# A change to a kernel

A Trainium2 kernel in raw Bass for eight cores. Each change is traced through the code before it is run; then its result is given, and at the end why.

## The inputs

From the reference program:

~~~python
D_MODEL = 1024
BATCH = 8
SEQ = 2048
DEPTH = 1
DEC_BATCH = 128
DEC_SEQ = 1
PAST_LEN = 16384
PAGE_SIZE = 128
POOL_WINDOWS = (2, 4, 8, 16)
N_POOL_GROUPS = len(POOL_WINDOWS)
POOL_WIDTH = D_MODEL // 2
POOL_GROUP = POOL_WIDTH // N_POOL_GROUPS
POOL_STATE = max(POOL_WINDOWS) - 1
GMLP_WIDTH = D_MODEL // 2
N_GMLP_GROUPS = 4
GMLP_GROUP = GMLP_WIDTH // N_GMLP_GROUPS
CHUNK = 128
D_FF = -(-8 * D_MODEL // (3 * 256)) * 256
IN_WIDTH = POOL_WIDTH + 2 * GMLP_WIDTH + 2 * D_MODEL
EPS = 1e-6
kernel_name = "pool_gmlp_gated_hybrid_step"
def setup_inputs(seed: int = 0) -> dict:
    key = jax.random.key(seed)
    ks = jax.random.split(key, 20)
    f32 = jnp.float32
    def nrm(k, shape, scale):
        return jax.random.normal(k, shape, f32) * scale
    def gain(k, shape):
        return 1.0 + 0.02 * jax.random.normal(k, shape, f32)
    return {
        "x_prompt": nrm(ks[0], (BATCH, SEQ, D_MODEL), 1.0),
        "x_sample": nrm(ks[1], (DEC_BATCH, DEC_SEQ, D_MODEL), 1.0),
        "state_pool": nrm(ks[2], (DEPTH, DEC_BATCH, POOL_STATE, POOL_WIDTH), 1.0),
        "w_in": nrm(ks[3], (DEPTH, D_MODEL, IN_WIDTH), D_MODEL ** -0.5),
        "g_mix": gain(ks[4], (DEPTH, D_MODEL)),
        "w_pool": nrm(ks[5], (DEPTH, N_POOL_GROUPS, POOL_GROUP, POOL_GROUP), POOL_GROUP ** -0.5),
        "s_pool": gain(ks[6], (DEPTH, POOL_WIDTH)),
        "w_s": nrm(ks[7], (DEPTH, N_GMLP_GROUPS, CHUNK, CHUNK), CHUNK ** -0.5),
        "b_s": gain(ks[8], (DEPTH, N_GMLP_GROUPS, CHUNK)),
        "g_v": gain(ks[9], (DEPTH, GMLP_WIDTH)),
        "w_pool_out": nrm(ks[10], (DEPTH, POOL_WIDTH, D_MODEL), POOL_WIDTH ** -0.5),
        "w_gmlp_out": nrm(ks[11], (DEPTH, GMLP_WIDTH, D_MODEL), GMLP_WIDTH ** -0.5),
        "w_out": nrm(ks[12], (DEPTH, D_MODEL, D_MODEL), D_MODEL ** -0.5),
        "g_ffn": gain(ks[13], (DEPTH, D_MODEL)),
        "w_gate": nrm(ks[14], (DEPTH, D_MODEL, D_FF), D_MODEL ** -0.5),
        "w_up": nrm(ks[15], (DEPTH, D_MODEL, D_FF), D_MODEL ** -0.5),
        "w_down": nrm(ks[16], (DEPTH, D_FF, D_MODEL), D_FF ** -0.5),
        "g_final": gain(ks[17], (D_MODEL,)),
    }
~~~

## The kernel

This version passes the check below. Parts that the changes do not touch are left out, as marked.

~~~python
import numpy as np
from contextlib import ExitStack
import concourse.bass as bass
import concourse.mybir as mybir
from concourse.bass_utils import run_bass_kernel_spmd
F32 = mybir.dt.float32
BF16 = mybir.dt.bfloat16
AF = mybir.ActivationFunctionType
ALU = mybir.AluOpType
D = 1024
DFF = 2816
NF = DFF // 128
SEQ = 2048
NSMP = 16
NCORES = 8
TPS = 1024
NSUP = SEQ // TPS
TW = TPS + NSMP
EPS = 1e-6
NSLOT = 4
SLOT_ELEMS = 4096
NBANK = 8
ENGS = ('sp', 'pool', 'act', 'dve', 'pe')
class Prog:
    def __init__(self):
        self.streams = {e: [] for e in ENGS}
        self.seq = {e: 0 for e in ENGS}
        self.waited = {e: {} for e in ENGS}
        self.lw = {}
        self.rd = {}
        self.dcnt = {}
    def _deps(self, eng, reads, writes):
        deps = []
        for r in reads:
            t = self.lw.get(r)
            if t is not None:
                deps.append(t)
        for w in writes:
            t = self.lw.get(w)
            if t is not None:
                deps.append(t)
            deps.extend(self.rd.get(w, ()))
        need = {}
        for (sk, val, peng) in deps:
            if peng == 'pe' and eng == 'pe':
                continue
            if self.waited[eng].get(sk, 0) >= val:
                continue
            if need.get(sk, 0) < val:
                need[sk] = val
        for sk, val in need.items():
            self.waited[eng][sk] = val
        return list(need.items())
    def _commit(self, tok, reads, writes):
        for r in reads:
            self.rd.setdefault(r, []).append(tok)
        for w in writes:
            self.lw[w] = tok
            self.rd[w] = []
    def op(self, eng, fn, reads=(), writes=()):
        waits = self._deps(eng, reads, writes)
        self.seq[eng] += 1
        sk = 'E_' + eng
        tok = (sk, self.seq[eng], eng)
        self._commit(tok, reads, writes)
        self.streams[eng].append((waits, fn, sk, 1))
        return tok
    def dma(self, q, fn, sk, reads=(), writes=()):
        waits = self._deps(q, reads, writes)
        self.dcnt[sk] = self.dcnt.get(sk, 0) + 16
        tok = (sk, self.dcnt[sk], None)
        self._commit(tok, reads, writes)
        self.streams[q].append((waits, fn, sk, 16))
        return tok
    def wait_all(self, eng, sks):
        waits = [(sk, self.dcnt[sk]) for sk in sks if self.dcnt.get(sk, 0) > 0]
        self.streams[eng].append((waits, None, None, 0))
    def sem_keys(self):
        keys = ['E_' + e for e in ('pool', 'act', 'dve', 'pe')]
        keys += sorted(self.dcnt.keys())
        return keys
    def run(self, eng, e, sems):
        for (waits, fn, sk, inc) in self.streams[eng]:
            for (wk, val) in waits:
                e.wait_ge(sems[wk], val)
            if fn is None:
                continue
            ins = fn(e)
            ins.then_inc(sems[sk], inc)
def build_nc():
    nc = bass.Bass("TRN2", target_bir_lowering=False)
    def din(name, shape):
        return nc.dram_tensor(name, list(shape), F32, kind="ExternalInput").ap()
    def dout(name, shape):
        return nc.dram_tensor(name, list(shape), F32, kind="ExternalOutput").ap()
    xp = din("xp", [SEQ, D])
    xs = din("xs", [NSMP, D])
    st = din("st", [NSMP * 15, 512])
    w_in = din("w_in", [D, 3584])
    g_mix = din("g_mix", [1, D])
    w_pool = din("w_pool", [4, 128, 128])
    s_pool = din("s_pool", [1, 512])
    w_s = din("w_s", [4, 128, 128])
    b_s = din("b_s", [1, 512])
    g_v = din("g_v", [1, 512])
    w_po = din("w_po", [512, D])
    w_go = din("w_go", [512, D])
    w_out = din("w_out", [D, D])
    g_ffn = din("g_ffn", [1, D])
    w_gate = din("w_gate", [D, DFF])
    w_up = din("w_up", [D, DFF])
    w_down = din("w_down", [DFF, D])
    g_fin = din("g_fin", [1, D])
    c_ident = din("c_ident", [128, 128])
    c_mask = din("c_mask", [128, 128])
    c_invcnt = din("c_invcnt", [128, 64])
    c_sel = din("c_sel", [120, 128])
    yp = dout("yp", [SEQ, D])
    ys = dout("ys", [NSMP, D])
    npp = dout("npp", [15, 512])
    nps = dout("nps", [NSMP, 15, 512])
    nvs = dout("nvs", [NSMP, 512])
    win_v = w_in.rearrange("(k p) m -> p k m", p=128)
    wpo_v = w_po.rearrange("(k p) m -> p k m", p=128)
    wgo_v = w_go.rearrange("(k p) m -> p k m", p=128)
    wout_v = w_out.rearrange("(k p) m -> p k m", p=128)
    wgate_v = w_gate.rearrange("(k p) m -> p k m", p=128)
    wup_v = w_up.rearrange("(k p) m -> p k m", p=128)
    wdown_v = w_down.rearrange("(f p) m -> p f m", p=128)
    st3 = st.rearrange("(b k) c -> b k c", k=15)
    es = ExitStack()
    with es:
        def sb(name, shape, dt):
            return es.enter_context(nc.sbuf_tensor(name, list(shape), dt))
        def ps(name, shape, dt):
            return es.enter_context(nc.psum_tensor(name, list(shape), dt))
        xbuf = sb("xbuf", [128, 9, D], F32)
        hT = sb("hT", [128, 8, TW], BF16)
        ovl = sb("ovl", [128, 25408], BF16)
        AB = sb("AB", [128, 2, 16 + TPS], F32)
        shr = sb("shr", [128, 2 * (16 + TPS)], F32)
# ... lines 142 to 146 left out
        AB_RES = [('ab', a_, k_) for a_ in range(2) for k_ in ('h', 0, 1, 2)]
        SHR_RES = ['t1', 't2'] + [('gab', a_, b_) for a_ in range(2) for b_ in range(2)]
        xstage_res = [AB_RES, AB_RES, SHR_RES, SHR_RES]
        ring = sb("ring", [128, NSLOT, SLOT_ELEMS], BF16)
        gmix_rep = sb("gmix_rep", [128, D], F32)
        gffn_rep = sb("gffn_rep", [128, D], F32)
        gfin_rep = sb("gfin_rep", [128, D], F32)
        gv_rep = sb("gv_rep", [128, 512], F32)
        ident_f = sb("ident_f", [128, 128], F32)
        ident_b = sb("ident_b", [128, 128], BF16)
        mask_f = sb("mask_f", [128, 128], F32)
        invcnt = sb("invcnt", [128, 4, 16], F32)
        sel = sb("sel", [120, 2, 4, 16], F32)
        stb = sb("stb", [120, 2, 512], F32)
        spT = sb("spT", [128, 4], F32)
        w00rep = sb("w00rep", [128, 4], F32)
        b0rep = sb("b0rep", [128, 4], F32)
        wpool_b = sb("wpool_b", [128, 4, 128], BF16)
        ws_nat = sb("ws_nat", [128, 4, 128], BF16)
        wsT = sb("wsT", [128, 4, 128], BF16)
        bs_rep = sb("bs_rep", [128, 4, 128], BF16)
        mhalf = sb("mhalf", [128, 1], F32)
        NCOL = 96
        ss = sb("ss", [128, NCOL], F32)
        ms = sb("ms", [128, NCOL], F32)
        rs = sb("rs", [128, NCOL], F32)
        halo = sb("halo", [128, 4, 16], F32)
        aTs = sb("aTs", [128, 4, 16], F32)
        stmp = sb("stmp", [128, 16], F32)
        tmp16 = sb("tmp16", [128, 16], F32)
        hb = sb("hb", [128, 2, D], BF16)
        junk = sb("junk", [128, 2, D], BF16)
        ftmp = sb("ftmp", [128, 2, 512], F32)
        gab = shr[:, 0:2048].rearrange("p (a b c) -> p a b c", a=2, b=2)
        vout = sb("vout", [16, 512], F32)
        nppbuf = sb("nppbuf", [16, 512], F32)
        npsbuf = sb("npsbuf", [16, 512], F32)
        o = 0
        pooled = ovl[:, o:o + 4 * TW].rearrange("p (g t) -> p g t", g=4); o += 4 * TW
        paT = ovl[:, o:o + 4 * TW].rearrange("p (g t) -> p g t", g=4); o += 4 * TW
        vtok = ovl[:, o:o + 9 * 512].rearrange("p (n c) -> p n c", n=9); o += 9 * 512
        sgT = ovl[:, o:o + 4 * TW].rearrange("p (g t) -> p g t", g=4); o += 4 * TW
        mergedT = ovl[:, o:o + 8 * TW].rearrange("p (g t) -> p g t", g=8); o += 8 * TW
        assert o <= 25408
        actT = ovl[:, 0:NF * TW].rearrange("p (f t) -> p f t", f=NF)
        PS = [ps("ps%d" % i, [128, 512], F32) for i in range(NBANK)]
        PSB = [p[:, :].bitcast(BF16).rearrange("p (k t) -> p k t", k=8) for p in PS]
        P = Prog()
        state = {'bank': 0, 'col': 0, 'hb': 0, 'ft': 0, 'ga': 0, 'cp': 0, 'jk': 0, 'yb': 0}
        held = set()
        def bank():
            while True:
                b = state['bank']
                state['bank'] = (b + 1) % NBANK
                if b not in held:
                    return b
        def newcol():
            c = state['col']
            state['col'] += 1
            assert c < NCOL
            return c
        def nxt(key, n):
            v = state[key]
            state[key] = (v + 1) % n
            return v
        def slot_view(slot, off, k, m):
            return ring[:, slot, off:off + k * m].rearrange("p (k m) -> p k m", k=k)
        blocks = []
        carry = {}
        for s in range(NSUP):
            for cb in (2, 0, 1):
                blocks.append([(0, 8, 512, win_v[:, :, cb * 512:(cb + 1) * 512])])
            for q in range(4):
                blocks.append([(0, 8, 256, win_v[:, :, 1536 + q * 256:1536 + (q + 1) * 256]),
                               (2048, 8, 256, win_v[:, :, 2560 + q * 256:2560 + (q + 1) * 256])])
                blocks.append([(0, 4, 256, wpo_v[:, :, q * 256:(q + 1) * 256]),
                               (1024, 4, 256, wgo_v[:, :, q * 256:(q + 1) * 256])])
            for half in range(2):
                blocks.append([(0, 8, 512, wout_v[:, :, half * 512:(half + 1) * 512])])
            for j in range(NF // 2):
                blocks.append([(0, 8, 256, wgate_v[:, :, j * 256:(j + 1) * 256]),
                               (2048, 8, 256, wup_v[:, :, j * 256:(j + 1) * 256])])
            for (f0, nf) in ((0, 6), (6, 8), (14, 8)):
                for half in range(2):
                    blocks.append([(0, nf, 512, wdown_v[:, f0:f0 + nf, half * 512:(half + 1) * 512])])
        rstate = {'issued': 0, 'next': 0}
        def ring_issue(j):
            slot = j % NSLOT
            for pi, (off, k, m, src) in enumerate(blocks[j]):
                dst = slot_view(slot, off, k, m)
                P.dma('pool',
                      (lambda e, dst=dst, src=src: e.dma_start(out=dst, in_=src)),
                      'w%d' % slot, reads=(), writes=[('ring', slot, pi)])
            fin = ('w%d' % slot, P.dcnt['w%d' % slot], None)
            for pi in range(len(blocks[j])):
                P.lw[('ring', slot, pi)] = fin
            rstate['issued'] = j + 1
        def ring_next():
            j = rstate['next']
            rstate['next'] += 1
            assert j < rstate['issued']
            slot = j % NSLOT
            return j, slot, [('ring', slot, 0), ('ring', slot, 1)]
        def ring_release(j):
            if j + NSLOT < len(blocks):
                assert rstate['issued'] == j + NSLOT
                ring_issue(j + NSLOT)
        cres = []
        def cdma(q, dst, src, res, noncontig=False, own=None):
            def fn(e, dst=dst, src=src):
                if noncontig:
                    with nc.allow_non_contiguous_dma(reason="tiny constant"):
                        return e.dma_start(out=dst, in_=src)
                return e.dma_start(out=dst, in_=src)
            if own is not None:
                P.dma(q, fn, own, reads=(), writes=[res])
                return
            sk = {'sp': 'cst', 'act': 'csta', 'pool': 'cstp'}[q]
            P.dma(q, fn, sk, reads=(), writes=[res])
            cres.append((sk, res))
        def xload(sidx, slot):
            R = 128 if slot < 8 else NSMP
            src = xp[sidx * TPS + slot * 128:sidx * TPS + (slot + 1) * 128, :] if slot < 8 else xs[:, :]
            P.dma('sp', (lambda e: e.dma_start(out=xbuf[:R, slot, :], in_=src)),
                  'x%d' % slot, reads=(), writes=[('x', slot, 0), ('x', slot, 1)])
        cdma('act', gmix_rep[:, :], g_mix[0:1, :].partition_broadcast(128), 'gmix', own='c_gmix')
        for slot in range(4):
            xload(0, slot)
        cdma('pool', ident_b[:, :], c_ident[:, :], 'ident_b', own='c_idb')
        for slot in range(4, 9):
            xload(0, slot)
        cdma('act', ident_f[:, :], c_ident[:, :], 'ident_f')
        cdma('act', mask_f[:, :], c_mask[:, :], 'mask_f')
        cdma('act', invcnt[:, :, :], c_invcnt.rearrange("p (g t) -> p g t", g=4), 'invcnt')
        cdma('act', sel[:, :, :, :], c_sel.rearrange("p (h g t) -> p h g t", h=2, g=4), 'sel')
        cdma('act', stb[:, 0, :], st[0:120, :], 'stb')
        cdma('act', stb[:, 1, :], st[120:240, :], 'stb1')
        cdma('sp', spT[:, :], s_pool.rearrange("o (g p) -> p (o g)", p=128), 'spT', True)
        cdma('sp', gv_rep[:, :], g_v[0:1, :].partition_broadcast(128), 'gv')
        cdma('sp', w00rep[:, :], w_s[:, 0, 0:1].rearrange("g o -> o g").partition_broadcast(128), 'w00', True)
        cdma('sp', b0rep[:, :], b_s.rearrange("o (g i) -> o g i", g=4)[:, :, 0].partition_broadcast(128), 'b0', True)
        def late_pool_consts():
            cdma('pool', wpool_b[:, :, :], w_pool.rearrange("g c d -> c g d"), 'wpool', own='c_wpool')
            cdma('pool', ws_nat[:, :, :], w_s.rearrange("g i j -> i g j"), 'ws_nat', own='c_wsnat')
            cdma('pool', bs_rep[:, :, :].rearrange("p g i -> p (g i)"), b_s[0:1, :].partition_broadcast(128),
                 'bs_rep', own='c_bsrep')
            for j in range(1, NSLOT):
                ring_issue(j)
        cdma('sp', gffn_rep[:, :], g_ffn[0:1, :].partition_broadcast(128), 'gffn')
        cdma('sp', gfin_rep[:, :], g_fin[0:1, :].partition_broadcast(128), 'gfin')
        for (sk, res) in cres:
            P.lw[res] = (sk, P.dcnt[sk], None)
        ring_issue(0)
        P.dma('sp', lambda e: e.dma_start(out=nps[:, 0:14, :], in_=st3[:, 1:15, :]), 'omisc')
        P.op('dve', lambda e: e.memset(ss[:, :], 0.0), writes=[('ss', c) for c in range(NCOL)])
        P.op('dve', lambda e: e.memset(mhalf[:, :], -0.5), writes=['mhalf'])
        def mm_group(out, lhs_fn, rhs_fn, n):
            def fn(e):
                ins = None
                for i in range(n):
                    ins = e.matmul(out=out, lhsT=lhs_fn(i), rhs=rhs_fn(i), start=(i == 0), stop=(i == n - 1))
                return ins
            return fn
        def rstd_stages(src_ap, R, width, src_res):
            k = newcol()
            def st_sq():
                ji = nxt('jk', 2)
                P.op('act', lambda e: e.activation(out=junk[:R, ji, 0:width], in_=src_ap, func=AF.Square,
                                                   accum_out=ss[:R, k:k + 1]),
                     reads=list(src_res), writes=[('ss', k), ('junk', ji)])
            def st_rs():
                P.op('dve', lambda e: e.tensor_scalar(out=ms[:R, k:k + 1], in0=ss[:R, k:k + 1],
                                                      scalar1=1.0 / width, scalar2=EPS,
                                                      op0=ALU.mult, op1=ALU.add),
                     reads=[('ss', k)], writes=[('ms', k)])
                P.op('pool', lambda e: e.tensor_tensor(out=rs[:R, k:k + 1], in0=ms[:R, k:k + 1],
                                                       in1=mhalf[:R, 0:1], op=ALU.pow),
                     reads=[('ms', k), 'mhalf'], writes=[('rs', k)])
            return k, st_sq, st_rs
        def rstd_chain(src_ap, R, width, src_res):
            k, a, b = rstd_stages(src_ap, R, width, src_res)
            a()
            b()
            return k
        def norm_stages(slot, R, col0, grep, gres, copy_eng=None, src=None, src_res=None):
            xres = [('x', slot, 0), ('x', slot, 1)] if src_res is None else list(src_res)
            xsrc = xbuf[:R, slot, :] if src is None else src
            k, st_sq, st_rs = rstd_stages(xsrc, R, D, xres)
            box = {}
            def st_h():
                hi = nxt('hb', 2)
                box['hi'] = hi
                P.op('dve', lambda e: e.scalar_tensor_tensor(out=hb[:R, hi, :], in0=xsrc,
                                                             scalar=rs[:R, k:k + 1], in1=grep[:R, :],
                                                             op0=ALU.mult, op1=ALU.mult),
                     reads=xres + [('rs', k), gres], writes=[('hb', hi)])
            def st_tr():
                hi = box['hi']
                b = bank()
                def trf(e):
                    ins = None
                    for kc in range(8):
                        ins = e.transpose(out=PSB[b][:, kc, :R], in_=hb[:R, hi, kc * 128:(kc + 1) * 128],
                                          identity=ident_b[:R, :R])
                    return ins
                P.op('pe', trf, reads=[('hb', hi), 'ident_b'], writes=[('ps', b)])
                src = PSB[b][:, :, :R]
                dst = hT[:, :, col0:col0 + R]
                ce = copy_eng if copy_eng is not None else 'act'
                if ce == 'act':
                    P.op('act', lambda e: e.activation(out=dst, in_=src, func=AF.Copy),
                         writes=[('hT', slot, 0), ('hT', slot, 1), ('ps', b)])
                else:
                    P.op('dve', lambda e: e.tensor_copy(out=dst, in_=src),
                         writes=[('hT', slot, 0), ('hT', slot, 1), ('ps', b)])
            return [st_sq, st_rs, st_h, st_tr]
        def pipeline(steps, lags):
            n = len(steps)
            for i in range(n + max(lags)):
                for si in range(len(lags)):
                    t = i - lags[si]
                    if 0 <= t < n:
                        steps[t][si]()
        def hT_res(tl):
            r = []
            for t in tl:
                r += [('hT', t, 0), ('hT', t, 1)]
            return r
        def ws_prep():
            wb_ = bank()
            def ws_tr(e):
                ins = None
                for g in range(4):
                    ins = e.transpose(out=PSB[wb_][:, g, :], in_=ws_nat[:, g, :], identity=ident_b[:, :])
                return ins
            P.op('pe', ws_tr, reads=['ws_nat', 'ident_b'], writes=[('ps', wb_)])
            for g in range(4):
                P.op('dve', lambda e, g=g: e.tensor_tensor(out=wsT[:, g, :], in0=PSB[wb_][:, g, :], in1=mask_f[:, :],
                                                           op=ALU.mult),
                     reads=['mask_f'], writes=[('wsT', g), ('ps', wb_)])
        for s in range(NSUP):
# ... lines 388 to 396 left out
            wv = slot_view(cslot, 0, 8, 512)
            def c_tile(slot, R, col0, wv=wv, cres_=cres_):
                b = bank()
                P.op('pe', mm_group(PS[b][:R, :],
                                    lambda i, col0=col0, R=R: hT[:, i, col0:col0 + R],
                                    lambda i, wv=wv: wv[:, i, :], 8),
                     reads=cres_ + hT_res([slot]), writes=[('ps', b)])
                fi = nxt('ft', 2)
                P.op('act', lambda e, b=b, fi=fi, R=R: e.activation(out=ftmp[:R, fi, :], in_=PS[b][:R, :],
                                                                   func=AF.Gelu_apprx_tanh),
                     reads=[], writes=[('ftmp', fi), ('ps', b)])
                k = rstd_chain(ftmp[:R, fi, :], R, 512, [('ftmp', fi)])
                if slot < 8:
                    P.op('dve', lambda e, fi=fi, R=R, k=k, slot=slot: e.scalar_tensor_tensor(
                        out=vtok[:R, slot, :], in0=ftmp[:R, fi, :], scalar=rs[:R, k:k + 1], in1=gv_rep[:R, :],
                        op0=ALU.mult, op1=ALU.mult),
                         reads=[('ftmp', fi), ('rs', k), 'gv'], writes=[('vtok', slot)])
                else:
                    P.op('dve', lambda e, fi=fi, R=R, k=k: e.scalar_tensor_tensor(
                        out=vout[:R, :], in0=ftmp[:R, fi, :], scalar=rs[:R, k:k + 1], in1=gv_rep[:R, :],
                        op0=ALU.mult, op1=ALU.mult),
                         reads=[('ftmp', fi), ('rs', k), 'gv'], writes=['vout'])
                    P.op('dve', lambda e, R=R, slot=slot: e.tensor_copy(out=vtok[:R, slot, :], in_=vout[:R, :]),
                         reads=['vout'], writes=[('vtok', slot)])
                    P.dma('sp', lambda e: e.dma_start(out=nvs[:, :], in_=vout[:NSMP, :]), 'omisc', reads=['vout'])
            if s == 0:
                pipeline([norm_stages(slot, R, col0, gmix_rep, 'gmix') for (slot, R, col0) in tts],
                         [0, 1, 2, 3])
                late_pool_consts()
            if s == 0:
                for (slot, R, col0) in tts:
                    c_tile(slot, R, col0)
                ws_prep()
            else:
                nsd = carry['nsd45']
                for c_ in (0, 1):
                    c_tile(*tts[c_])
                for t_ in (6, 7):
                    nsd[t_][3]()
                for (slot, R, col0) in tts[2:]:
                    c_tile(slot, R, col0)
            ring_release(cj)
            bj, bslot, bres = ring_next()
            wv = slot_view(bslot, 0, 8, 512)
            b4_list = []
            deferred_ops = []
            npp_pending = []
            for g in range(4):
# ... lines 445 to 449 left out
                else:
                    P.op('dve', lambda e, ai=ai, g=g: e.tensor_copy(out=AB[:, ai, 0:16], in_=halo[:, g, :]),
                         reads=[('halo', g)], writes=[('ab', ai, 'h')])
                for ci, (c0, W, tl) in enumerate(nts):
                    b = bank()
                    P.op('pe', mm_group(PS[b][:, :W],
                                        lambda i, g=g, wv=wv: wv[:, i, g * 128:(g + 1) * 128],
                                        lambda i, c0=c0, W=W: hT[:, i, c0:c0 + W], 8),
                         reads=bres + hT_res(tl), writes=[('ps', b)])
                    Wp = min(W, TPS - c0)
                    P.op('act', lambda e, b=b, ai=ai, c0=c0, W=Wp: e.activation(
                        out=AB[:, ai, 16 + c0:16 + c0 + W], in_=PS[b][:, :W], func=AF.Copy),
                         reads=[], writes=[('ab', ai, ci), ('ps', b)])
                    if Wp < W:
                        P.op('act', lambda e, b=b, g=g, Wp=Wp, W=W: e.activation(
                            out=aTs[:, g, :], in_=PS[b][:, Wp:W], func=AF.Copy),
                             reads=[], writes=[('aTs', g), ('ps', b)])
                while npp_pending:
                    npp_pending.pop(0)()
                def pool_chain(g=g, w=w, ai=ai, abres=abres, defer=False):
                    def OP(*a_, **k_):
                        if defer:
                            deferred_ops.append(lambda: P.op(*a_, **k_))
                        else:
                            P.op(*a_, **k_)
                    L = TPS
                    A = AB[:, ai, :]
                    OP('dve', lambda e, A=A: e.tensor_tensor(out=t1[:, 1:16 + L], in0=A[:, 1:16 + L],
                                                               in1=A[:, 0:15 + L], op=ALU.add),
                         reads=abres, writes=['t1'])
                    if g >= 1:
                        OP('dve', lambda e: e.tensor_tensor(out=t2[:, 3:16 + L], in0=t1[:, 3:16 + L],
                                                              in1=t1[:, 1:14 + L], op=ALU.add),
                             reads=['t1'], writes=['t2'])
                    if g >= 2:
# ... lines 485 to 508 left out
                        def npp_ops(A=A, g=g, abres=abres):
                            b = bank()
                            P.op('pe', lambda e: e.transpose(out=PS[b][:15, 0:128], in_=A[:, L + 1:L + 16],
                                                             identity=ident_f[:, :]),
                                 reads=abres + ['ident_f'], writes=[('ps', b)])
                            P.op('act', lambda e: e.activation(out=nppbuf[:15, g * 128:(g + 1) * 128],
                                                               in_=PS[b][:15, 0:128], func=AF.Copy),
                                 reads=[], writes=[('nppbuf', g), ('ps', b)])
# ... lines 517 to 553 left out
                def atr(e, b=b):
                    ins = None
                    for g in range(4):
                        ins = e.transpose(out=PS[b][:NSMP, g * 128:(g + 1) * 128], in_=aTs[:, g, :],
                                          identity=ident_f[:, :])
                    return ins
# ... lines 560 to 581 left out
                    def spat(e, bS=bS, g=g, ptl=ptl):
                        ins = None
                        for j, tslot in enumerate(ptl):
                            ins = e.matmul(out=PS[bS][:, j * 128:(j + 1) * 128],
                                           lhsT=vtok[:, tslot, g * 128:(g + 1) * 128], rhs=wsT[:, g, :],
                                           start=True, stop=True)
                        return ins
# ... lines 589 to 622 left out
            for q in range(4):
# ... lines 624 to 629 left out
                for dl in range(2):
                    d = 2 * q + dl
                    for (c0, W, tl) in nts:
# ... lines 633 to 648 left out
                        P.op('pe', mm_group(PS[bP][:, :W],
                                            lambda i, dl=dl, pow_=pow_: pow_[:, i, dl * 128:(dl + 1) * 128],
                                            lambda i, c0=c0, W=W: paT[:, i, c0:c0 + W], 4),
                             reads=fres + [('paT', gg, c0) for gg in range(4)], writes=[('ps', bP)])
                        P.op('dve', lambda e, bP=bP, gi=gi, W=W: e.tensor_tensor(
                            out=gab[:, gi, 0, :W], in0=gab[:, gi, 0, :W], in1=PS[bP][:, :W], op=ALU.mult),
                             reads=[('gab', gi, 0)], writes=[('gab', gi, 0), ('ps', bP)])
                        P.op('pe', mm_group(PS[bQ][:, :W],
                                            lambda i, dl=dl, gow=gow: gow[:, i, dl * 128:(dl + 1) * 128],
                                            lambda i, c0=c0, W=W: sgT[:, i, c0:c0 + W], 4),
                             reads=fres + [('sgT', gg, c0) for gg in range(4)], writes=[('ps', bQ)])
                        P.op('dve', lambda e, bQ=bQ, gi=gi, W=W: e.tensor_tensor(
                            out=gab[:, gi, 1, :W], in0=gab[:, gi, 1, :W], in1=PS[bQ][:, :W], op=ALU.mult),
                             reads=[('gab', gi, 1)], writes=[('gab', gi, 1), ('ps', bQ)])
                        P.op('dve', lambda e, gi=gi, d=d, c0=c0, W=W: e.tensor_tensor(
                            out=mergedT[:, d, c0:c0 + W], in0=gab[:, gi, 0, :W], in1=gab[:, gi, 1, :W], op=ALU.add),
                             reads=[('gab', gi, 0), ('gab', gi, 1)], writes=[('mergedT', d, c0)])
                ring_release(ej)
                ring_release(fj)
            def h_mm(gw, uw, hres, fl, c0, W, tl):
                bG = bank(); bU = bank()
                P.op('pe', mm_group(PS[bG][:, :W],
                                    lambda i: gw[:, i, fl * 128:(fl + 1) * 128],
                                    lambda i: hT[:, i, c0:c0 + W], 8),
                     reads=hres + hT_res(tl), writes=[('ps', bG)])
                P.op('pe', mm_group(PS[bU][:, :W],
                                    lambda i: uw[:, i, fl * 128:(fl + 1) * 128],
                                    lambda i: hT[:, i, c0:c0 + W], 8),
                     reads=hres + hT_res(tl), writes=[('ps', bU)])
                return bG, bU
            def h_evac(f, c0, W, bG, bU):
                fi = nxt('ft', 2)
                P.op('act', lambda e: e.activation(out=ftmp[:, fi, :W], in_=PS[bG][:, :W], func=AF.Silu),
                     reads=[], writes=[('ftmp', fi), ('ps', bG)])
                P.op('dve', lambda e: e.tensor_tensor(
                    out=actT[:, f, c0:c0 + W], in0=ftmp[:, fi, :W], in1=PS[bU][:, :W], op=ALU.mult),
                     reads=[('ftmp', fi)], writes=[('actT', f, c0), ('ps', bU)])
# ... lines 686 to 694 left out
            for (slot, R, col0) in tts:
                def st_mm(slot=slot, R=R, col0=col0):
                    c0n = chunk_of[slot]
                    for half in range(2):
# ... lines 699 to 707 left out
                ns = norm_stages(slot, R, col0, gffn_rep, 'gffn', copy_eng='act')
                def st0(st_mm=st_mm, sq=ns[0]):
                    st_mm()
                    sq()
# ... lines 712 to 744 left out
            for bk, (f0, nf) in enumerate(fgroups[:2]):
                for half in range(2):
# ... lines 747 to 755 left out
                    for (slot, R, col0) in tts:
                        def st_mm(slot=slot, R=R, col0=col0, wv=wv, ires=ires, half=half, f0=f0, nf=nf):
                            c0n = chunk_of[slot]
                            b = bank()
# ... lines 760 to 788 left out
            for (slot, R, col0) in (tts[4:] + tts[:4]):
                def st_mm(slot=slot, R=R, col0=col0, f0=f0, nf=nf, wvs_=wvs_, iress=iress):
                    c0n = chunk_of[slot]
                    for half in range(2):
# ... lines 793 to 804 left out
                def st0(st_mm=st_mm, st_sq=st_sq):
                    st_mm()
                    st_sq()
# ... lines 808 to 845 left out
            ring_release(ij1)
        P.wait_all('sp', ['o0', 'o1', 'o2', 'o3', 'o4', 'omisc'])
        sems = {}
        for key in P.sem_keys():
            sems[key] = es.enter_context(nc.semaphore(key))
        with nc.Block() as block:
            @block.sync
            def _(e):
                P.run('sp', e, sems)
            @block.gpsimd
            def _(e):
                P.run('pool', e, sems)
            @block.scalar
            def _(e):
                P.run('act', e, sems)
            @block.vector
            def _(e):
                P.run('dve', e, sems)
            @block.tensor
            def _(e):
                P.run('pe', e, sems)
    return nc
def _consts():
    ident = np.eye(128, dtype=np.float32)
    mask = np.triu(np.ones((128, 128), dtype=np.float32))
    invcnt = np.zeros((128, 4, 16), dtype=np.float32)
    sel = np.zeros((120, 2, 4, 16), dtype=np.float32)
    for g in range(4):
        w = 2 ** (g + 1)
        for t in range(16):
            invcnt[:, g, t] = 1.0 / min(w, t + 1)
        for bl in range(8):
            for k in range(15):
                if k >= 16 - w:
                    for h in range(2):
                        sel[bl * 15 + k, h, g, 8 * h + bl] = 1.0 / w
    return ident, mask, invcnt.reshape(128, 64), sel.reshape(120, 128)
_NC_CACHE = {}
def kernel(x_prompt, x_sample, state_pool, w_in, g_mix, w_pool, s_pool, w_s, b_s, g_v,
           w_pool_out, w_gmlp_out, w_out, g_ffn, w_gate, w_up, w_down, g_final):
    f = lambda a: np.ascontiguousarray(np.asarray(a, dtype=np.float32))
    if 'nc' not in _NC_CACHE:
        _NC_CACHE['nc'] = build_nc()
    nc = _NC_CACHE['nc']
    ident, mask, invcnt, sel = _consts()
    x_prompt = f(x_prompt); x_sample = f(x_sample); state_pool = f(state_pool)
    shared = {
        "w_in": f(w_in)[0], "g_mix": f(g_mix).reshape(1, D), "w_pool": f(w_pool)[0],
        "s_pool": f(s_pool).reshape(1, 512), "w_s": f(w_s)[0], "b_s": f(b_s).reshape(1, 512),
        "g_v": f(g_v).reshape(1, 512), "w_po": f(w_pool_out)[0], "w_go": f(w_gmlp_out)[0],
        "w_out": f(w_out)[0], "g_ffn": f(g_ffn).reshape(1, D), "w_gate": f(w_gate)[0],
        "w_up": f(w_up)[0], "w_down": f(w_down)[0], "g_fin": f(g_final).reshape(1, D),
        "c_ident": ident, "c_mask": mask, "c_invcnt": invcnt, "c_sel": sel,
    }
    in_maps = []
    for c in range(NCORES):
        m = dict(shared)
        m["xp"] = x_prompt[c]
        m["xs"] = np.ascontiguousarray(x_sample[c * NSMP:(c + 1) * NSMP, 0, :])
        m["st"] = np.ascontiguousarray(state_pool[0, c * NSMP:(c + 1) * NSMP].reshape(NSMP * 15, 512))
        in_maps.append(m)
    res = run_bass_kernel_spmd(nc, in_maps, core_ids=list(range(NCORES)))
    rr = res.results
    y_prompt = np.stack([rr[c]["yp"] for c in range(NCORES)], axis=0).astype(np.float32)
    y_sample = np.concatenate([rr[c]["ys"] for c in range(NCORES)], axis=0).reshape(128, 1, D).astype(np.float32)
    new_pool_prompt = np.stack([rr[c]["npp"] for c in range(NCORES)], axis=0)[None].astype(np.float32)
    new_pool_sample = np.concatenate([rr[c]["nps"] for c in range(NCORES)], axis=0)[None].astype(np.float32)
    new_v_sample = np.concatenate([rr[c]["nvs"] for c in range(NCORES)], axis=0).reshape(1, 128, 1, 512).astype(np.float32)
    return (y_prompt, y_sample, new_pool_prompt, new_pool_sample, new_v_sample)
~~~

## The check

Each version is built for the chip and then run in the instruction-level simulator with its race detector on. The run must end, and the outputs must be finite and agree with the reference within bounds. A version can fail by a data race, a semaphore race, a deadlock, NaN or inf, wrong values, a read of memory that it has not written, or a refusal by the build. The simulator fills memory that was never written with NaN and refuses most reads of bytes that still belong to an earlier tile.

## Change 1, to the kernel above

~~~diff
--- before.py
+++ after.py
@@ -21,6 +21,23 @@
 SLOT_ELEMS = 4096
 NBANK = 8
 ENGS = ('sp', 'pool', 'act', 'dve', 'pe')
+def _wblocks():
+    out = []
+    for cb in (2, 0, 1):
+        out.append([('w_in', 8, cb * 512, 512)])
+    for q in range(4):
+        out.append([('w_in', 8, 1536 + q * 256, 256), ('w_in', 8, 2560 + q * 256, 256)])
+        out.append([('w_po', 4, q * 256, 256), ('w_go', 4, q * 256, 256)])
+    for half in range(2):
+        out.append([('w_out', 8, half * 512, 512)])
+    for j in range(NF // 2):
+        out.append([('w_gate', 8, j * 256, 256), ('w_up', 8, j * 256, 256)])
+    for (f0, nf) in ((0, 6), (6, 8), (14, 8)):
+        for half in range(2):
+            out.append([('w_down%d' % f0, nf, half * 512, 512)])
+    return out
+WBLOCKS = _wblocks()
+WTOT = 128 * sum(k * m for blk in WBLOCKS for (_, k, _, m) in blk)
 class Prog:
     def __init__(self):
         self.streams = {e: [] for e in ENGS}
@@ -96,20 +113,14 @@
     xp = din("xp", [SEQ, D])
     xs = din("xs", [NSMP, D])
     st = din("st", [NSMP * 15, 512])
-    w_in = din("w_in", [D, 3584])
+    wpk = din("wpk", [1, WTOT])
     g_mix = din("g_mix", [1, D])
     w_pool = din("w_pool", [4, 128, 128])
     s_pool = din("s_pool", [1, 512])
     w_s = din("w_s", [4, 128, 128])
     b_s = din("b_s", [1, 512])
     g_v = din("g_v", [1, 512])
-    w_po = din("w_po", [512, D])
-    w_go = din("w_go", [512, D])
-    w_out = din("w_out", [D, D])
     g_ffn = din("g_ffn", [1, D])
-    w_gate = din("w_gate", [D, DFF])
-    w_up = din("w_up", [D, DFF])
-    w_down = din("w_down", [DFF, D])
     g_fin = din("g_fin", [1, D])
     c_ident = din("c_ident", [128, 128])
     c_mask = din("c_mask", [128, 128])
@@ -120,13 +131,6 @@
     npp = dout("npp", [15, 512])
     nps = dout("nps", [NSMP, 15, 512])
     nvs = dout("nvs", [NSMP, 512])
-    win_v = w_in.rearrange("(k p) m -> p k m", p=128)
-    wpo_v = w_po.rearrange("(k p) m -> p k m", p=128)
-    wgo_v = w_go.rearrange("(k p) m -> p k m", p=128)
-    wout_v = w_out.rearrange("(k p) m -> p k m", p=128)
-    wgate_v = w_gate.rearrange("(k p) m -> p k m", p=128)
-    wup_v = w_up.rearrange("(k p) m -> p k m", p=128)
-    wdown_v = w_down.rearrange("(f p) m -> p f m", p=128)
     st3 = st.rearrange("(b k) c -> b k c", k=15)
     es = ExitStack()
     with es:
@@ -188,6 +192,7 @@
         sgT = ovl[:, o:o + 4 * TW].rearrange("p (g t) -> p g t", g=4); o += 4 * TW
         mergedT = ovl[:, o:o + 8 * TW].rearrange("p (g t) -> p g t", g=8); o += 8 * TW
         assert o <= 25408
+        vg = ovl[:, 12 * TW + 9 * 512:12 * TW + 9 * 512 + 8 * 1024].bitcast(F32).rearrange("p (n c) -> p n c", n=8)
         actT = ovl[:, 0:NF * TW].rearrange("p (f t) -> p f t", f=NF)
         PS = [ps("ps%d" % i, [128, 512], F32) for i in range(NBANK)]
         PSB = [p[:, :].bitcast(BF16).rearrange("p (k t) -> p k t", k=8) for p in PS]
@@ -211,35 +216,23 @@
             return v
         def slot_view(slot, off, k, m):
             return ring[:, slot, off:off + k * m].rearrange("p (k m) -> p k m", k=k)
-        blocks = []
+        offs = []
+        o_ = 0
+        for blk in WBLOCKS:
+            e_ = sum(k * m for (_, k, _, m) in blk)
+            offs.append((o_, e_))
+            o_ += 128 * e_
+        blocks = offs * NSUP
         carry = {}
-        for s in range(NSUP):
-            for cb in (2, 0, 1):
-                blocks.append([(0, 8, 512, win_v[:, :, cb * 512:(cb + 1) * 512])])
-            for q in range(4):
-                blocks.append([(0, 8, 256, win_v[:, :, 1536 + q * 256:1536 + (q + 1) * 256]),
-                               (2048, 8, 256, win_v[:, :, 2560 + q * 256:2560 + (q + 1) * 256])])
-                blocks.append([(0, 4, 256, wpo_v[:, :, q * 256:(q + 1) * 256]),
-                               (1024, 4, 256, wgo_v[:, :, q * 256:(q + 1) * 256])])
-            for half in range(2):
-                blocks.append([(0, 8, 512, wout_v[:, :, half * 512:(half + 1) * 512])])
-            for j in range(NF // 2):
-                blocks.append([(0, 8, 256, wgate_v[:, :, j * 256:(j + 1) * 256]),
-                               (2048, 8, 256, wup_v[:, :, j * 256:(j + 1) * 256])])
-            for (f0, nf) in ((0, 6), (6, 8), (14, 8)):
-                for half in range(2):
-                    blocks.append([(0, nf, 512, wdown_v[:, f0:f0 + nf, half * 512:(half + 1) * 512])])
         rstate = {'issued': 0, 'next': 0}
         def ring_issue(j):
             slot = j % NSLOT
-            for pi, (off, k, m, src) in enumerate(blocks[j]):
-                dst = slot_view(slot, off, k, m)
-                P.dma('pool',
-                      (lambda e, dst=dst, src=src: e.dma_start(out=dst, in_=src)),
-                      'w%d' % slot, reads=(), writes=[('ring', slot, pi)])
-            fin = ('w%d' % slot, P.dcnt['w%d' % slot], None)
-            for pi in range(len(blocks[j])):
-                P.lw[('ring', slot, pi)] = fin
+            off, ne = blocks[j]
+            dst = ring[:, slot, 0:ne]
+            src = wpk[0:1, off:off + 128 * ne].rearrange("o (p e) -> (o p) e", p=128)
+            P.dma('pool',
+                  (lambda e, dst=dst, src=src: e.dma_start(out=dst, in_=src)),
+                  'w%d' % slot, reads=(), writes=[('ring', slot, 0), ('ring', slot, 1)])
             rstate['issued'] = j + 1
         def ring_next():
             j = rstate['next']
@@ -270,36 +263,35 @@
             P.dma('sp', (lambda e: e.dma_start(out=xbuf[:R, slot, :], in_=src)),
                   'x%d' % slot, reads=(), writes=[('x', slot, 0), ('x', slot, 1)])
         cdma('act', gmix_rep[:, :], g_mix[0:1, :].partition_broadcast(128), 'gmix', own='c_gmix')
-        for slot in range(4):
+        for slot in range(9):
             xload(0, slot)
         cdma('pool', ident_b[:, :], c_ident[:, :], 'ident_b', own='c_idb')
-        for slot in range(4, 9):
-            xload(0, slot)
-        cdma('act', ident_f[:, :], c_ident[:, :], 'ident_f')
-        cdma('act', mask_f[:, :], c_mask[:, :], 'mask_f')
-        cdma('act', invcnt[:, :, :], c_invcnt.rearrange("p (g t) -> p g t", g=4), 'invcnt')
-        cdma('act', sel[:, :, :, :], c_sel.rearrange("p (h g t) -> p h g t", h=2, g=4), 'sel')
-        cdma('act', stb[:, 0, :], st[0:120, :], 'stb')
-        cdma('act', stb[:, 1, :], st[120:240, :], 'stb1')
-        cdma('sp', spT[:, :], s_pool.rearrange("o (g p) -> p (o g)", p=128), 'spT', True)
-        cdma('sp', gv_rep[:, :], g_v[0:1, :].partition_broadcast(128), 'gv')
-        cdma('sp', w00rep[:, :], w_s[:, 0, 0:1].rearrange("g o -> o g").partition_broadcast(128), 'w00', True)
-        cdma('sp', b0rep[:, :], b_s.rearrange("o (g i) -> o g i", g=4)[:, :, 0].partition_broadcast(128), 'b0', True)
+        ring_issue(0)
         def late_pool_consts():
+            cdma('pool', ws_nat[:, :, :], w_s.rearrange("g i j -> i g j"), 'ws_nat', own='c_wsnat')
+            ring_issue(1)
             cdma('pool', wpool_b[:, :, :], w_pool.rearrange("g c d -> c g d"), 'wpool', own='c_wpool')
-            cdma('pool', ws_nat[:, :, :], w_s.rearrange("g i j -> i g j"), 'ws_nat', own='c_wsnat')
             cdma('pool', bs_rep[:, :, :].rearrange("p g i -> p (g i)"), b_s[0:1, :].partition_broadcast(128),
                  'bs_rep', own='c_bsrep')
-            for j in range(1, NSLOT):
+            for j in range(2, NSLOT):
                 ring_issue(j)
-        cdma('sp', gffn_rep[:, :], g_ffn[0:1, :].partition_broadcast(128), 'gffn')
-        cdma('sp', gfin_rep[:, :], g_fin[0:1, :].partition_broadcast(128), 'gfin')
-        for (sk, res) in cres:
-            P.lw[res] = (sk, P.dcnt[sk], None)
-        ring_issue(0)
+        cdma('sp', gv_rep[:, :], g_v[0:1, :].partition_broadcast(128), 'gv', own='c_gv')
+        cdma('sp', mask_f[:, :], c_mask[:, :], 'mask_f', own='c_mask')
+        cdma('sp', invcnt[:, :, :], c_invcnt.rearrange("p (g t) -> p g t", g=4), 'invcnt', own='c_inv')
+        cdma('sp', sel[:, :, :, :], c_sel.rearrange("p (h g t) -> p h g t", h=2, g=4), 'sel', own='c_sel')
+        cdma('sp', stb[:, 0, :], st[0:120, :], 'stb', own='c_stb0')
+        cdma('sp', stb[:, 1, :], st[120:240, :], 'stb1', own='c_stb1')
+        cdma('sp', ident_f[:, :], c_ident[:, :], 'ident_f', own='c_idf')
+        cdma('sp', spT[:, :], s_pool.rearrange("o (g p) -> p (o g)", p=128), 'spT', True, own='c_sp')
+        cdma('sp', w00rep[:, :], w_s[:, 0, 0:1].rearrange("g o -> o g").partition_broadcast(128), 'w00', True, own='c_w00')
+        cdma('sp', b0rep[:, :], b_s.rearrange("o (g i) -> o g i", g=4)[:, :, 0].partition_broadcast(128), 'b0', True, own='c_b0')
+        cdma('sp', gffn_rep[:, :], g_ffn[0:1, :].partition_broadcast(128), 'gffn', own='c_gffn')
+        cdma('sp', gfin_rep[:, :], g_fin[0:1, :].partition_broadcast(128), 'gfin', own='c_gfin')
         P.dma('sp', lambda e: e.dma_start(out=nps[:, 0:14, :], in_=st3[:, 1:15, :]), 'omisc')
+        P.op('dve', lambda e: e.memset(mhalf[:, :], -0.5), writes=['mhalf'])
+        P.op('act', lambda e: e.activation(out=tmp16[:, 0:1], in_=mhalf[:, 0:1], func=AF.Gelu_apprx_tanh),
+             reads=['mhalf'], writes=['tmp16'])
         P.op('dve', lambda e: e.memset(ss[:, :], 0.0), writes=[('ss', c) for c in range(NCOL)])
-        P.op('dve', lambda e: e.memset(mhalf[:, :], -0.5), writes=['mhalf'])
         def mm_group(out, lhs_fn, rhs_fn, n):
             def fn(e):
                 ins = None
@@ -419,14 +411,68 @@
                     P.op('dve', lambda e, R=R, slot=slot: e.tensor_copy(out=vtok[:R, slot, :], in_=vout[:R, :]),
                          reads=['vout'], writes=[('vtok', slot)])
                     P.dma('sp', lambda e: e.dma_start(out=nvs[:, :], in_=vout[:NSMP, :]), 'omisc', reads=['vout'])
+            v_sq, v_rest = [], []
             if s == 0:
-                pipeline([norm_stages(slot, R, col0, gmix_rep, 'gmix') for (slot, R, col0) in tts],
-                         [0, 1, 2, 3])
-                late_pool_consts()
-            if s == 0:
-                for (slot, R, col0) in tts:
-                    c_tile(slot, R, col0)
-                ws_prep()
+                kv = [newcol() for _ in range(9)]
+                def v_src(slot, R):
+                    return (vg[:, slot, :], ('vg', slot)) if slot < 8 else (ftmp[:R, 0, :], ('ftmp', 0))
+                def head_stages(slot, R, col0, wv=wv, cres_=cres_):
+                    ns = norm_stages(slot, R, col0, gmix_rep, 'gmix', copy_eng=('dve' if slot % 2 else 'act'))
+                    vs, vres = v_src(slot, R)
+                    def st_c():
+                        b = bank()
+                        P.op('pe', mm_group(PS[b][:R, :], lambda i: hT[:, i, col0:col0 + R],
+                                            lambda i: wv[:, i, :], 8),
+                             reads=cres_ + hT_res([slot]), writes=[('ps', b)])
+                        P.op('act', lambda e: e.activation(out=vs, in_=PS[b][:R, :], func=AF.Gelu_apprx_tanh),
+                             reads=[], writes=[vres, ('ps', b)])
+                    def sq():
+                        ji = nxt('jk', 2)
+                        P.op('act', lambda e: e.activation(out=junk[:R, ji, 0:512], in_=vs, func=AF.Square,
+                                                           accum_out=ss[:R, kv[slot]:kv[slot] + 1]),
+                             reads=[vres], writes=[('ss', kv[slot]), ('junk', ji)])
+                    v_sq.append(sq)
+                    return ns + [st_c]
+                def v_tail(lo, hi):
+                    ka, kb = kv[lo], kv[hi - 1] + 1
+                    P.op('dve', lambda e: e.tensor_scalar(out=ms[:, ka:kb], in0=ss[:, ka:kb], scalar1=1.0 / 512,
+                                                          scalar2=EPS, op0=ALU.mult, op1=ALU.add),
+                         reads=[('ss', k_) for k_ in range(ka, kb)], writes=[('ms', k_) for k_ in range(ka, kb)])
+                    P.op('pool', lambda e: e.tensor_tensor(out=rs[:, ka:kb], in0=ms[:, ka:kb],
+                                                           in1=mhalf[:, 0:1].to_broadcast([128, kb - ka]), op=ALU.pow),
+                         reads=[('ms', k_) for k_ in range(ka, kb)] + ['mhalf'],
+                         writes=[('rs', k_) for k_ in range(ka, kb)])
+                    for slot in range(lo, hi):
+                        k = kv[slot]
+                        if slot < 8:
+                            P.op('pool', lambda e, slot=slot, k=k: e.tensor_scalar(
+                                out=vg[:, slot, :], in0=vg[:, slot, :], scalar1=rs[:, k:k + 1], scalar2=None,
+                                op0=ALU.mult),
+                                 reads=[('vg', slot), ('rs', k)], writes=[('vg', slot)])
+                            P.op('pool', lambda e, slot=slot: e.tensor_tensor(
+                                out=vtok[:, slot, :], in0=vg[:, slot, :], in1=gv_rep[:, :], op=ALU.mult),
+                                 reads=[('vg', slot), 'gv'], writes=[('vtok', slot)])
+                        else:
+                            P.op('pool', lambda e, k=k: e.tensor_scalar(
+                                out=vout[:, :], in0=ftmp[:NSMP, 0, :], scalar1=rs[:NSMP, k:k + 1], scalar2=None,
+                                op0=ALU.mult),
+                                 reads=[('ftmp', 0), ('rs', k)], writes=['vout'])
+                            P.op('pool', lambda e: e.tensor_tensor(
+                                out=vout[:, :], in0=vout[:, :], in1=gv_rep[:NSMP, :], op=ALU.mult),
+                                 reads=['vout', 'gv'], writes=['vout'])
+                            P.op('pool', lambda e: e.tensor_copy(out=vtok[:NSMP, 8, :], in_=vout[:, :]),
+                                 reads=['vout'], writes=[('vtok', 8)])
+                            P.dma('sp', lambda e: e.dma_start(out=nvs[:, :], in_=vout[:, :]), 'omisc', reads=['vout'])
+                hsteps = [head_stages(slot, R, col0) for (slot, R, col0) in tts]
+                lags = [0, 0, 1, 2, 3]
+                for i_ in range(len(hsteps) + 3):
+                    for si_ in (0, 1, 2, 4, 3):
+                        t_ = i_ - lags[si_]
+                        if 0 <= t_ < len(hsteps):
+                            hsteps[t_][si_]()
+                    if i_ == 2:
+                        late_pool_consts()
+                v_rest = [(3, lambda: v_tail(0, 4)), (8, lambda: v_tail(4, 9)), (9, ws_prep)]
             else:
                 nsd = carry['nsd45']
                 for c_ in (0, 1):
@@ -464,6 +510,12 @@
                         P.op('act', lambda e, b=b, g=g, Wp=Wp, W=W: e.activation(
                             out=aTs[:, g, :], in_=PS[b][:, Wp:W], func=AF.Copy),
                              reads=[], writes=[('aTs', g), ('ps', b)])
+                    it_ = g * len(nts) + ci
+                    if it_ < len(v_sq):
+                        v_sq[it_]()
+                    for (at_, fn_) in v_rest:
+                        if at_ == it_:
+                            fn_()
                 while npp_pending:
                     npp_pending.pop(0)()
                 def pool_chain(g=g, w=w, ai=ai, abres=abres, defer=False):
@@ -662,7 +714,8 @@
                              reads=[('gab', gi, 1)], writes=[('gab', gi, 1), ('ps', bQ)])
                         P.op('dve', lambda e, gi=gi, d=d, c0=c0, W=W: e.tensor_tensor(
                             out=mergedT[:, d, c0:c0 + W], in0=gab[:, gi, 0, :W], in1=gab[:, gi, 1, :W], op=ALU.add),
-                             reads=[('gab', gi, 0), ('gab', gi, 1)], writes=[('mergedT', d, c0)])
+                             reads=[('gab', gi, 0), ('gab', gi, 1)],
+                             writes=[('mergedT', d, c0)] + ([('vg', t_) for t_ in range(8)] if s == 0 else []))
                 ring_release(ej)
                 ring_release(fj)
             def h_mm(gw, uw, hres, fl, c0, W, tl):
@@ -889,12 +942,18 @@
     nc = _NC_CACHE['nc']
     ident, mask, invcnt, sel = _consts()
     x_prompt = f(x_prompt); x_sample = f(x_sample); state_pool = f(state_pool)
+    wd = f(w_down)[0]
+    mats = {"w_in": f(w_in)[0], "w_po": f(w_pool_out)[0], "w_go": f(w_gmlp_out)[0], "w_out": f(w_out)[0],
+            "w_gate": f(w_gate)[0], "w_up": f(w_up)[0],
+            "w_down0": wd[0:768], "w_down6": wd[768:1792], "w_down14": wd[1792:2816]}
+    packed = np.concatenate([
+        np.concatenate([mats[n][:, c:c + m].reshape(k, 128, m).transpose(1, 0, 2).reshape(128, k * m)
+                        for (n, k, c, m) in blk], axis=1).reshape(-1)
+        for blk in WBLOCKS]).reshape(1, WTOT)
     shared = {
-        "w_in": f(w_in)[0], "g_mix": f(g_mix).reshape(1, D), "w_pool": f(w_pool)[0],
+        "wpk": packed, "g_mix": f(g_mix).reshape(1, D), "w_pool": f(w_pool)[0],
         "s_pool": f(s_pool).reshape(1, 512), "w_s": f(w_s)[0], "b_s": f(b_s).reshape(1, 512),
-        "g_v": f(g_v).reshape(1, 512), "w_po": f(w_pool_out)[0], "w_go": f(w_gmlp_out)[0],
-        "w_out": f(w_out)[0], "g_ffn": f(g_ffn).reshape(1, D), "w_gate": f(w_gate)[0],
-        "w_up": f(w_up)[0], "w_down": f(w_down)[0], "g_fin": f(g_final).reshape(1, D),
+        "g_v": f(g_v).reshape(1, 512), "g_ffn": f(g_ffn).reshape(1, D), "g_fin": f(g_final).reshape(1, D),
         "c_ident": ident, "c_mask": mask, "c_invcnt": invcnt, "c_sel": sel,
     }
     in_maps = []
~~~

### Trace

1. The diff in order.
 - `_wblocks`, `WBLOCKS`, `WTOT`: host-side list of weight blocks.
 - Inputs: seven weight tensors become one `wpk` [1, WTOT]; the `win_v`...`wdown_v` views go.
 - `vg`: an F32 view of `ovl`, [128, 8, 512].
 - `blocks = offs * NSUP`; `ring_issue` makes one DMA on `w0`..`w3` per slot.
 - Constants: each DMA has its own semaphore, on `sp`; `ring_issue(0)` is moved up; `late_pool_consts` is reordered.
 - `mhalf` memset is moved up; a Gelu writes `tmp16[:, 0:1]`.
 - Head for s=0: `head_stages`, `v_tail`, `v_sq`, `v_rest`, using `vg`, `ftmp[.,0]`, `ss/ms/rs`, `vtok`, `vout`.
 - A loop: hooks at `it_`. mergedT writes also name `('vg', t_)`.
 - Host: `packed`.

2. Weight packing. Does the slot hold the old layout? Per super block: 3 + 8 + 2 + 11 + 6 = 30 blocks, the same order as before. Block 0 is `('w_in', 8, 1024, 512)`, ne = 4096. Block 3 (q=0) is 2048 + 2048, so the second part begins at 2048, as the old offset did. Block 4 is 1024 + 1024, matching offset 1024. The first two w_down blocks are 6*512 = 3072 each, from `wd[0:768]`, 768 = 6*128; the other four are 1024 rows = 8*128. `reshape(k, 128, m).transpose(1, 0, 2)` gives row p, then k, then m, which is "(k p) m -> p k m". Device offsets advance by `128 * e_` and the host concatenates blocks of 128*ne floats. The layout agrees. Total about 14.4M floats.

3. The ring DMA operand. `wpk[0:1, off:off+128*ne].rearrange("o (p e) -> (o p) e", p=128)` has shape [128, ne], equal to `ring[:, slot, 0:ne]`. The group `(o p)` merges a size-1 axis of outer step WTOT with step ne; with one element on o, the merge names the same addresses. Whether the builder accepts it is not printed, and nothing shows a refusal. The cast F32 to BF16 is issued from `pool`, and the Trainium skill's DMA page ties casts to that queue. A row is at most 16 KiB.

4. Ring semaphores. `ring_issue(0)` gives w0=16; `late_pool_consts` at `i_ == 2` issues 1, 2, 3, so issued = 4. `ring_release(cj)` with j=0 asserts issued == 4, true, then issues 4 into slot 0. Its write list carries both pieces, so `_deps` gathers the previous DMA and PE readers of either. Could one slot have two DMAs in flight on one semaphore? No: block 4 waits for w0>=16 or for PE readers that themselves waited on it. `ring_next` for `bj` returns 1 < issued.

5. vg placement. 12*1040 + 4608 = 17088, which is also mergedT's start (pooled 4160, paT 4160, vtok 4608, sgT 4160). It is 8192 elements long, ending at 25280, below 25408. Byte 34176 is a multiple of 4 and the row 25408 is even, so the F32 view is aligned. It shares bytes with mergedT and with the upper part of actT only (actT ends at 22880).

6. Does anything overwrite vg early, or read it late? Its last readers are the pool `tensor_tensor` ops into vtok, at `it_` 3 and 8. The first mergedT write in s=0 lists `('vg', 0..7)` among writes, so DVE waits for the E_pool tokens of those readers. actT comes later through mergedT's own chain. At s=1 no vg access is made. The alias is ordered by that added write list.

7. Head pipeline by hand. i=0: stages 0, 1 for t=0. i=1: stages 0, 1 for t=1, then st_h(0) into hb 0. i=2: stages for t=2, st_h(1) into hb 1, st_tr(0) reads hb 0; then late constants. i=3: st_h(2) into hb 0 after st_tr(0) is recorded, so it waits on PE; st_c(0) reads hT slot 0; st_tr(1). Middle, i=6: t=6, st_h(5), st_c(3), st_tr(4). Last, i=11: only st_c(8). `box['hi']` is set one trip before st_tr. `b`, `vs`, `col0` are locals of each call, so no late binding.

8. Could the reordering of issue deadlock? Each stream is filled in program order and each wait names a token issued earlier in the program. Pool mixes DMA triggers and compute, and that only delays them: `ring_issue(4)` waits for PE reads of block 0, all of which were issued before it and none of which needs `v_tail`. No cycle arises.

9. Hook indices. `v_sq` has one entry per tile of tts. Lines 388 to 396 are left out, so tts and nts are not printed. The nine `xload(0, slot)` and three `('ab', a, 0..2)` resources point to 9 tiles and 3 chunks, giving it_ = 0..11. it_=3: v_sq[3] first, then `v_tail(0, 4)`, all four ss ready. it_=8: v_sq[8], then `v_tail(4, 9)`. it_=9: ws_prep. All fall inside 12 trips, before the printed spat group that reads vtok and wsT.

10. v_tail data. kv is nine consecutive columns, so `ka:kb` is 4 and then 5 columns; column use is 18 as before. Slot 8 writes ss only on 16 rows: are rows 16..127 unwritten? The full `ss` memset covers them; they give ms = 1e-6 and rs = 1000, finite and unused. The sq op on ACT waits for the memset, and DVE waits for sq. `rs[:, k]` is a pool output read by the next pool op; `_deps` skips only pe to pe, so an E_pool wait is emitted, which the Trainium skill's GPSIMD page demands when cores cross, and here partitions do not cross anyway. All operands are SBUF, so Pool never touches PSUM.

11. ftmp slot 0. Slot 8's gelu writes it on rows 0:16; sq and v_tail read it at it_=8. Does another op overwrite it in between? The printed A loop uses AB and aTs only; `c_tile` is no longer called in s=0. pool_chain is partly left out; its printed part uses t1 and t2. Later users name `('ftmp', fi)` and wait for the pool reader. vout: pool writes, then the DMA reads with `reads=['vout']`; `omisc` is waited only at its final total.

12. The removed block `P.lw[res] = (sk, P.dcnt[sk], None)`. It made every reader of any csta constant wait for all of csta, and likewise for cst. Now a reader waits only for the names it lists. Would a reader listing 'stb' but reading stb[:, 1] be exposed? The printed readers are exact: `'gv'`, `'mask_f'`, `ident_f`, `gffn`, `gmix`. smp_ops, which uses sel and stb, is left out, and so are the readers of spT, w00 and b0. The resource 'stb1' exists separately, which fits a reader that lists it, but that cannot be settled here.

13. Small additions. The Gelu reads mhalf after E_dve and writes tmp16 under that name; -0.5 is finite. `copy_eng='dve'` reads PSUM with one tensor input and writes SBUF, legal by the PSUM page; the bank is guarded by `('ps', b)`. `scalar2=None` with op0 alone, and `to_broadcast` on mhalf, are ordinary operand forms as far as the printed code shows. About 12 semaphores are added, under the 256 on the core, of which some are reserved.

14. Weighing. No certain fault was found. The riskiest new access is the mergedT write over vg, closed by `[('vg', t_) for t_ in range(8)]` in its writes. The open point is a hidden reader of a constant that relied on the shared semaphore, which would show as a data race; after it, builder acceptance of the `(o p)` merge. The forecast is a pass.

Verdict before the run: it passes the check (chance of passing: 77 in 100).

### Result

The version passed the check. It also gave the right result on a Trainium2 chip.

## Why change 1 passed

A near version read memory that it had not written, or went out of bounds:

~~~text
RuntimeError: Attempt to read data for sbuf tensor ring (id: 12) accessed memory that's uninitialized
~~~

From that version to this one:

~~~diff
--- before.py
+++ after.py
@@ -417,5 +417,5 @@
                 def v_src(slot, R):
                     return (vg[:, slot, :], ('vg', slot)) if slot < 8 else (ftmp[:R, 0, :], ('ftmp', 0))
-                def head_stages(slot, R, col0):
+                def head_stages(slot, R, col0, wv=wv, cres_=cres_):
                     ns = norm_stages(slot, R, col0, gmix_rep, 'gmix', copy_eng=('dve' if slot % 2 else 'act'))
                     vs, vres = v_src(slot, R)
~~~

The weakest place is the lambda in `st_c`, `lambda i: wv[:, i, :]`. `mm_group` only returns `fn`; `P.run` calls it inside `nc.Block()`, after both passes of `for s in range(NSUP)`. A free name in it is looked up then, while the dependencies in `P.op` are fixed at record time. `wv` is a variable of `build_nc` that is rebound straight after the head, by `wv = slot_view(bslot, 0, 8, 512)`, and by later blocks.

`def head_stages(slot, R, col0, wv=wv, cres_=cres_):` fixes the value at definition, in the pass s = 0, when `wv` is slot 0's view. The matmul then reads the slot that `reads=cres_ + hT_res([slot])` waits for.

Without the default, the operand is whatever slot view `wv` held last, while the wait still covers slot 0 only. Slots 1 to 3 are loaded by `late_pool_consts` on semaphores that this matmul never waits for. The message, tensor `ring` read uninitialized, fits that; which slot was read is not printed, but it cannot be slot 0, which the wait covers whole. `cres_` is read at record time, so its default changes nothing in that run. The rule comes from the code and from Python's name lookup.

The `vg` over `mergedT` alias is held separately by the added `('vg', t_)` writes.

The trace in hindsight. No step that the forecast rests on is false; step 1 is loose where it puts the constants on `sp`, since `gmix` stays on `act`, and `ident_b` and the three late constants stay on `pool`. The outcome was forecast without the line that matters most: step 7 tested late binding and closed on "`b`, `vs`, `col0` are locals of each call", leaving out `wv`, the one name in that lambda that the outer code rebinds. Steps 5 and 6 do close the `vg` alias: 17088 to 25280, ordered by the added writes. The result settles the doubts of step 3 (the `(o p)` merge builds), step 12 (no race from a reader of a constant was reported) and step 13 (`scalar2=None` and `to_broadcast` are accepted). Step 9 inferred 9 tiles and 3 chunks from other lines, as `tts` and `nts` are left out; step 12 could not see the readers in the left-out lines.

To carry over. Where a closure recorded now is run after the loops end, check each free name in it, weight views first, for a later rebinding; a default argument, or a local of each call, must fix the operand to the buffer whose resource the recorded wait names.
